# A change to a kernel

A Trainium2 kernel in raw Bass for eight cores. Each change is traced through the code before it is run; then its result is given, and at the end why.

## The inputs

From the reference program:

~~~python
D_MODEL = 1024
BATCH = 32
SEQ = 2048
DEPTH = 1
DEC_BATCH = 32
DEC_SEQ = 16
PAST_LEN = 2048
CHUNK = 64
LRU_WIDTH = D_MODEL // 2
ATTN_WIDTH = D_MODEL - LRU_WIDTH
HEAD_DIM = 64
N_HEADS = ATTN_WIDTH // HEAD_DIM
N_LRU_BLOCKS = 8
LRU_BLOCK = LRU_WIDTH // N_LRU_BLOCKS
CONV_WIDTH = 4
LRU_C = 8.0
LEFT_CHUNKS = 8
BAND = (LEFT_CHUNKS + 1) * CHUNK
MAX_REL = 128
D_FF = ((8 * D_MODEL // 3 + 255) // 256) * 256
IN_COLS = 2 * LRU_WIDTH + 3 * ATTN_WIDTH
EPS = 1e-6
CACHE_ROWS = min(LEFT_CHUNKS * CHUNK, PAST_LEN)
def setup_inputs(seed: int = 0) -> dict:
    key = jax.random.key(seed)
    ks = jax.random.split(key, 24)
    f32 = jnp.float32
    def nrm(k, shape, s):
        return s * jax.random.normal(k, shape, f32)
    u = jax.random.uniform(ks[14], (DEPTH, LRU_WIDTH), f32, 0.9, 0.999)
    s = u ** (1.0 / LRU_C)
    lam = jnp.log(s) - jnp.log1p(-s)
    return {
        'x_prompt': nrm(ks[0], (BATCH, SEQ, D_MODEL), 1.0),
        'x_sample': nrm(ks[1], (DEC_BATCH, DEC_SEQ, D_MODEL), 1.0),
        'state_conv': nrm(ks[2], (DEPTH, DEC_BATCH, CONV_WIDTH - 1, LRU_WIDTH), 1.0),
        'state_lru': nrm(ks[3], (DEPTH, DEC_BATCH, LRU_WIDTH), 0.5),
        'cache_k': nrm(ks[4], (DEPTH, DEC_BATCH, CACHE_ROWS, N_HEADS, HEAD_DIM), 1.0),
        'cache_v': nrm(ks[5], (DEPTH, DEC_BATCH, CACHE_ROWS, N_HEADS, HEAD_DIM), 1.0),
        'norm_mix': 1.0 + nrm(ks[6], (DEPTH, D_MODEL), 0.05),
        'w_in': nrm(ks[7], (DEPTH, D_MODEL, IN_COLS), D_MODEL ** -0.5),
        'conv_w': nrm(ks[8], (DEPTH, CONV_WIDTH, LRU_WIDTH), CONV_WIDTH ** -0.5),
        'conv_b': nrm(ks[9], (DEPTH, LRU_WIDTH), 0.02),
        'lru_wa': nrm(ks[10], (DEPTH, N_LRU_BLOCKS, LRU_BLOCK, LRU_BLOCK), LRU_BLOCK ** -0.5),
        'lru_ba': nrm(ks[11], (DEPTH, LRU_WIDTH), 0.02),
        'lru_wx': nrm(ks[12], (DEPTH, N_LRU_BLOCKS, LRU_BLOCK, LRU_BLOCK), LRU_BLOCK ** -0.5),
        'lru_bx': nrm(ks[13], (DEPTH, LRU_WIDTH), 0.02),
        'lru_lambda': lam,
        'rel_bias': nrm(ks[15], (DEPTH, N_HEADS, 2 * MAX_REL + 1), 0.1),
        'norm_lru_out': 1.0 + nrm(ks[16], (DEPTH, LRU_WIDTH), 0.05),
        'norm_attn_out': 1.0 + nrm(ks[17], (DEPTH, ATTN_WIDTH), 0.05),
        'w_out': nrm(ks[18], (DEPTH, D_MODEL, D_MODEL), D_MODEL ** -0.5),
        'norm_ffn': 1.0 + nrm(ks[19], (DEPTH, D_MODEL), 0.05),
        'w_gate': nrm(ks[20], (DEPTH, D_MODEL, D_FF), D_MODEL ** -0.5),
        'w_up': nrm(ks[21], (DEPTH, D_MODEL, D_FF), D_MODEL ** -0.5),
        'w_down': nrm(ks[22], (DEPTH, D_FF, D_MODEL), D_FF ** -0.5),
        'norm_final': 1.0 + nrm(ks[23], (D_MODEL,), 0.05),
    }
~~~

## The kernel

This version passes the check below. Parts that the changes do not touch are left out, as marked.

~~~python
import numpy as np
from contextlib import ExitStack
import concourse.bass as bass
import concourse.mybir as mybir
from concourse.bass_utils import run_bass_kernel_spmd
F32 = mybir.dt.float32
BF16 = mybir.dt.bfloat16
AF = mybir.ActivationFunctionType
ALU = mybir.AluOpType
D = 1024
LW = 512
DFF = 2816
NF = 22
INC = 2560
EPS = 1e-6
NEG = -30000.0
NCD = dict(allow_slow_non_contiguous=True)
C0 = 0.7978845608028654
C1 = 0.7978845608028654 * 0.044715
B_IN = [0, 1, 2, 3]
B_INV = 4
B_INK = 5
B_OUT = [6, 7]
B_GU = list(range(8, 19))
B_DN = list(range(19, 25))
NBLK = 25
NFW = 5
NMW = 5
NSLOTS = 66
SS1, R1, SS2, R2, SS3, R3, SSA, SL0, RL, SCA = (0, 4, 8, 12, 16, 20, 24, 28, 32, 36)
T1C, T2C, T3C, TAC, TLC, RS, SQL = (40, 44, 48, 52, 56, 60, 68)
IN_ORDER = [8, 9, 10, 11, 12, 13, 14, 15, 0, 1, 4, 5, 2, 3, 6, 7]
def tiles_of(NSEQ, SEQ, NS, DSEQ):
    NT = SEQ // 512
    tiles = []
    for s in range(NSEQ):
        for t in range(NT):
            tiles.append(dict(kind="p", s=s, t=t, nb=4, nr=128, ntok=512, nseg=1, L=512, last=(t == NT - 1),
                              row0=s * SEQ + t * 512, woff=(t % 2) * 512, vblk=[(4 * t + b) % 8 for b in range(4)]))
    tiles.append(dict(kind="s", s=0, t=0, nb=1, nr=NS * DSEQ, ntok=NS * DSEQ, nseg=NS, L=DSEQ, last=True, row0=0,
                      woff=512, vblk=[4]))
    return tiles
def units_of(T, NS):
    out = []
    if T["kind"] == "p":
        for m in range(4):
            for hg in range(2):
                kbs = [kb for kb in range(5) if 4 * T["t"] + m - 4 + kb >= 0]
                out += [(m, hg, kb, kb == kbs[0], kb == kbs[-1]) for kb in kbs]
    else:
        for sq in range(NS):
            for hg in range(2):
                out += [(sq, hg, cb, sq == 0 and cb == 0, False) for cb in range(4)]
        out += [(NS, hg, 4, False, True) for hg in range(2)]
    return out
def rounds_of(T, NS):
    us = units_of(T, NS)
    if T["kind"] == "s":
        return [[i, i + 1] for i in range(0, len(us), 2)] + [[]]
    out = []
    for i, (m, hg, kb, fst, lst) in enumerate(us):
        if fst or len(out[-1]) == 3:
            out.append([])
        out[-1].append(i)
    return out + [[]]
def plan_of(T, NS):
    plan = [[] for _ in range(NSLOTS)]
    def put(s, *step):
        plan[s].append(step)
    for b in range(T["nb"]):
        put(10 + b, "sq1", b)
        put(11 + b, "xs1", b)
        put(12 + b, "t1", b)
    for i, m in enumerate(IN_ORDER[:8]):
        put(16 + i, "in", m)
    for b in range(T["nb"]):
        put(24 + b, "v", b)
        if T["last"]:
            put(24 + b, "k", b)
    for i, m in enumerate(IN_ORDER[8:]):
        put(28 + i, "in", m)
    if T["kind"] == "p":
        for i in range(len(rounds_of(T, NS))):
            put(28 + i, "att", i)
        for m in range(4):
            put(45 if m == 3 else 33 + 4 * m, "sqA", m)
    else:
        for sq in range(NS):
            for half in range(2):
                put(25 + 7 * sq + half, "ckx", sq, half)
                put(26 + 7 * sq + half, "ck", sq, half)
            for i in range(4):
                put((28, 30, 31, 32)[i] + 7 * sq, "att", 4 * sq + i)
            put(29 + 7 * sq, "cv", sq, 0)
            put(30 + 7 * sq, "cv", sq, 1)
        put(54, "att", 4 * NS)
        put(55, "att", 4 * NS + 1)
        put(56, "sqA", 0)
    for pr in range(2):
        for q in range(2):
            c = 2 * pr + q
            put((29, 39)[pr] + q, "conv", c)
            put((30, 40)[pr] + q, "ucb", c)
            put((31, 38)[pr] + q, "gelA", c)
            put((33, 40)[pr] + q, "gelB", c)
            put((34, 41)[pr] + q, "ga", c)
            put((36, 43)[pr], "root", c)
            put((37, 44)[pr] + q, "scan", c)
        put((40, 47)[pr], "ssl", pr)
    put(47, "rl")
    s = 48 if T["kind"] == "p" else 56
    put(s, "sca")
    for b in range(T["nb"]):
        put(s + 1 + b, "yab", b)
        put(s + 2 + b, "tA", b)
        put(s + 3 + b, "o", b, 0)
        put(s + 3 + b, "o", b, 1)
        put(s + 4 + b, "sq2", b)
        put(s + 6 + b, "xs2", b)
        put(s + 7 + b, "t2", b)
    return plan
def build(NSEQ, SEQ, NS, DSEQ=16):
    nc = bass.Bass("TRN2", target_bir_lowering=False)
    dt = lambda n, s, k="ExternalInput", d=F32: nc.dram_tensor(n, s, d, kind=k).ap()
# ... lines 125 to 148 left out
    O = "ExternalOutput"
# ... lines 150 to 160 left out
    ext = dt("ext", [8, 640], "Internal")
    ext2 = dt("ext2", [8, 128, 640], "Internal")
    tiles = tiles_of(NSEQ, SEQ, NS, DSEQ)
    J = len(tiles)
    BLK, UN, GRP, KV, LAST = [0], [0], [0], [0], [0]
    for T in tiles:
        BLK.append(BLK[-1] + T["nb"])
        UN.append(UN[-1] + len(units_of(T, NS)))
        GRP.append(GRP[-1] + (8 if T["kind"] == "p" else 2))
        KV.append(KV[-1] + (2 * T["nb"] if T["last"] else 0))
        LAST.append(LAST[-1] + T["last"])
    units = [units_of(T, NS) for T in tiles]
    rounds = [rounds_of(T, NS) for T in tiles]
    plans = [plan_of(T, NS) for T in tiles]
    mix = lambda p, s: plans[p][s] if p < J else []
    def chunk(j, s):
        return ("gu"[s % 2], s // 2) if s < 2 * NF else ("d", (s - 2 * NF) // 11, (s - 2 * NF) % 11)
    fturn, mturn, xturn, fn, mn, mlast = {}, {}, {}, [0] * 4, [0] * 3, 0
    f_loads, m_loads, now = [], [], 0
    def take_f(key, bank):
        fturn[key] = (bank, fn[bank])
        fn[bank] += 1
    def take_m(key, nbank):
        nonlocal mlast
        mlast = (mlast + 1) % nbank
        mturn[key] = (mlast, mn[mlast])
        mn[mlast] += 1
# ... lines 188 to 210 left out
                nbank = 3 if tiles[p]["kind"] == "p" else 2
# ... lines 212 to 241 left out
        for half in range(2):
# ... lines 243 to 245 left out
    with ExitStack() as es:
        sb = lambda n, s, d=F32: es.enter_context(nc.sbuf_tensor(n, s, d))
        sem = lambda n: es.enter_context(nc.semaphore(n))
        fw = sb("fw", [128, NFW, 2048], BF16)
        mw = sb("mw", [128, NMW, 2048], BF16)
        X = sb("X", [128, 2, 4, D])
# ... lines 252 to 260 left out
        ucb = sb("ucb", [128, 2, 512], BF16)
        y2 = sb("y2", [128, 2, 512], BF16)
        pT = sb("pT", [128, 4, 512], BF16)
        ya = sb("ya", [128, 4, 512])
        yab = sb("yab", [128, 2, 512], BF16)
        xsb = sb("xsb", [128, 2, D], BF16)
        biasT = sb("biasT", [128, 3, 8, 128], BF16)
        biasN = sb("biasN", [64, 8, 64], BF16)
        scr = sb("scr", [128, 2, 512])
        gfin = sb("gfin", [128, D])
        gw = sb("gw", [128, 2, 4, 128], BF16)
        ident = sb("ident", [128, 128], BF16)
        ones = sb("ones", [128, 2], BF16)
# ... lines 274 to 277 left out
        pp = lambda n: es.enter_context(nc.psum_tensor(n, [128, 512], F32))
# ... lines 279 to 281 left out
        CW = lambda j, c: cst[:, j * 4 + c: j * 4 + c + 1]
        CB = lambda c: cst[:, 16 + c: 17 + c]
        HBA = lambda c: cst[:, 20 + c: 21 + c]
        HBX = lambda c: cst[:, 24 + c: 25 + c]
        C8 = lambda c: cst[:, 28 + c: 29 + c]
        HC8 = lambda c: cst[:, 32 + c: 33 + c]
        LAM = cst[:, 36:40]
        EM05 = cst[:, 40:41]
        EP05 = cst[:, 41:42]
        CBH = cst[:, 48:56]
        with ExitStack() as es1:
# ... lines 293 to 295 left out
            identf = scr[:, 0, 0:128]
            E8 = gbuf[0:8, 0:2, :].rearrange("p a c -> p (a c)")[:, 0:640]
            B34 = tmp[:, 0, :, :].rearrange("p a c -> p (a c)").rearrange("p (i h c) -> p i h c", i=2, h=8)
            BNf = scr[0:64, 1, :].rearrange("p (h c) -> p h c", h=8)
            u_misc, u_e0, u_e1, u_e2 = sem("u_misc"), sem("u_e0"), sem("u_e1"), sem("u_e2")
            u_stg, u_wsc = [sem("u_stg0"), sem("u_stg1")], [sem("u_wsc0"), sem("u_wsc1")]
            u_gst, u_mask, u_bn, u_id, u_half, u_lam, u_ext, u_b, u_cvt_act, u_cvt_dve = (
                sem("u_" + n) for n in ("gst", "mask", "bn", "id", "half", "lam", "ext", "b", "cvt_act", "cvt_dve"))
            n_stg = [0, 0]
            on_act = lambda i: i % 5 in (0, 2, 4)
            stg_at, act_at, dve_at, parts = [], [], [], [0]
            for blk in range(NBLK):
                n_stg[blk % 2] += 16 * (2 if blk in B_GU else 1)
                stg_at.append(n_stg[blk % 2])
# ... lines 310 to 362 left out
            def _(sp):
# ... lines 364 to 397 left out
                for blk in range(NBLK):
                    if blk >= 2:
                        sp.wait_ge(u_cvt_act, act_at[blk - 2])
                        sp.wait_ge(u_cvt_dve, dve_at[blk - 2])
                    for dst, src in sources(blk):
                        sp.dma_start(out=dst, in_=src).then_inc(u_stg[blk % 2], 16)
                sp.wait_ge(u_wsc[0], 16 * 13)
                sp.wait_ge(u_wsc[1], 16 * 12)
            N_MISC = 16 * (2 + 2 + 1 + 4 + 1 + 1 + 1 + 16)
            @block.gpsimd
            def _(g):
                g.memset(gst[:], 0.0).then_inc(u_gst, 1)
                g.memset(cst[:, 40:41], -0.5).then_inc(u_half, 1)
                g.memset(cst[:, 41:42], 0.5).then_inc(u_half, 1)
                g.memset(identf[:], 0.0).then_inc(u_id, 1)
                g.wait_ge(u_id, 1)
                g.affine_select(out=identf[:], in_=identf[:], pattern=[[-1, 128]], compare_op=ALU.not_equal, fill=1.0,
                                base=0, channel_multiplier=1).then_inc(u_id, 1)
                g.memset(BNf[:], NEG).then_inc(u_bn, 1)
                g.memset(ones[:], 1.0).then_inc(u_half, 1)
                for blk in range(8):
                    g.memset(vext[:, blk, :, 64:65], 1.0).then_inc(u_half, 1)
                g.memset(qT[:], 0.0).then_inc(u_half, 1)
                g.memset(hprev[:], 0.0).then_inc(u_half, 1)
                g.memset(upre[:], 0.0).then_inc(u_half, 1)
                g.memset(biasT[:, 0, :, :], 0.0).then_inc(u_mask, 1)
                g.wait_ge(u_mask, 1)
                g.memset(biasT[0:64, 0, :, 64:128], NEG).then_inc(u_mask, 1)
                g.wait_ge(u_b, 4)
                g.memset(biasT[64:128, 2, :, 0:64], NEG).then_inc(u_mask, 1)
                for blk in range(NBLK):
                    g.wait_ge(u_cvt_act, act_at[blk])
                    g.wait_ge(u_cvt_dve, dve_at[blk])
                    g.dma_start(out=wsc[blk][:, 0:used(blk)], in_=obf[:, blk % 2, 0:used(blk)]).then_inc(u_wsc[blk % 2], 16)
            @block.vector
            def _(v):
                v.wait_ge(u_misc, N_MISC)
                v.tensor_copy(out=E8[:, 257:640], in_=E8[:, 256:257].to_broadcast([8, 383])).then_inc(u_ext, 1)
                v.tensor_scalar(out=cst[:, 20:28], in0=cst[:, 20:28], scalar1=0.5, scalar2=None, op0=ALU.mult)
                v.tensor_copy(out=gw[:], in_=gst[:])
                v.wait_ge(u_id, 2)
                v.tensor_copy(out=ident[:], in_=identf[:])
                v.wait_ge(u_lam, 2)
                v.tensor_scalar(out=cst[:, 28:32], in0=cst[:, 44:48], scalar1=-8.0, scalar2=None, op0=ALU.mult)
                v.tensor_scalar(out=cst[:, 32:36], in0=cst[:, 44:48], scalar1=-4.0, scalar2=None, op0=ALU.mult)
                v.wait_ge(u_e2, 96)
                for i in range(2):
                    v.tensor_tensor(out=B34[:, i, :, :], in0=B34[:, i, :, :],
                                    in1=CBH.unsqueeze(2).to_broadcast([128, 8, 128]), op=ALU.subtract).then_inc(u_b, 1)
                    v.wait_ge(u_b, 2 * i + 1)
                    v.tensor_scalar(out=biasT[:, 1 + i, :, :], in0=B34[:, i, :, :], scalar1=8.0, scalar2=None,
                                    op0=ALU.mult).then_inc(u_b, 1)
                v.tensor_tensor(out=BNf[:], in0=BNf[:], in1=CBH[0:64, :].unsqueeze(2).to_broadcast([64, 8, 64]),
                                op=ALU.subtract).then_inc(u_b, 1)
                v.wait_ge(u_b, 5)
                v.tensor_scalar(out=biasN[:], in0=BNf[:], scalar1=8.0, scalar2=None, op0=ALU.mult).then_inc(u_b, 1)
                for blk in range(NBLK):
                    v.wait_ge(u_stg[blk % 2], stg_at[blk])
                    if blk >= 2:
                        v.wait_ge(u_wsc[blk % 2], 16 * (blk // 2))
                    for k, (iv, ov, gain) in enumerate(views(blk)):
                        if not on_act(parts[blk] + k):
                            if gain is None:
                                v.tensor_copy(out=ov, in_=iv).then_inc(u_cvt_dve, 1)
                            else:
                                v.tensor_scalar(out=ov, in0=iv, scalar1=gain, scalar2=None,
                                                op0=ALU.mult).then_inc(u_cvt_dve, 1)
            @block.scalar
            def _(a):
                a.wait_ge(u_misc, N_MISC)
                a.activation(out=cst[:, 44:48], in_=LAM, func=AF.Exp, scale=-1.0).then_inc(u_lam, 1)
                a.wait_ge(u_lam, 1)
                a.activation(out=cst[:, 44:48], in_=cst[:, 44:48], func=AF.Ln, bias=1.0).then_inc(u_lam, 1)
                for blk in range(NBLK):
                    a.wait_ge(u_stg[blk % 2], stg_at[blk])
                    if blk >= 2:
                        a.wait_ge(u_wsc[blk % 2], 16 * (blk // 2))
                    for k, (iv, ov, gain) in enumerate(views(blk)):
                        if on_act(parts[blk] + k):
                            a.activation(out=ov, in_=iv, func=AF.Copy,
                                         scale=1.0 if gain is None else gain).then_inc(u_cvt_act, 1)
        block = es.enter_context(nc.Block())
        s_f = [sem("f%d" % i) for i in range(NFW)]
# ... lines 481 to 488 left out
        f_taken = [sem("f_taken%d" % i) for i in range(4)]
        m_filled = [sem("m_filled%d" % i) for i in range(3)]
        m_taken = [sem("m_taken%d" % i) for i in range(3)]
        p_pv, p_dn = sem("p_pv"), sem("p_dn")
        a_sq1, a_ucb, a_gsq, a_e1, a_e2, a_tg, a_sqrt, a_sqA, a_sq2, a_tanh, a_sq3, a_cv = (
            sem("a_" + n) for n in ("sq1", "ucb", "gsq", "e1", "e2", "tg", "sqrt", "sqA", "sq2", "tanh", "sq3", "cv"))
        d_xs1, d_cv, d_iu, d_gl, d_b, d_scan, d_yl, d_rc, d_fin, d_ssl, d_yab, d_xs2, d_y, d_ck = (
            sem("d_" + n) for n in ("xs1", "conv", "iu", "gl", "b", "scan", "yl", "rc", "fin", "ssl", "yab", "xs2", "y", "ck"))
        g_t1, g_r1, g_hist, g_g1, g_g2, g_hp, g_y2, g_rl, g_sql, g_ta, g_sa, g_sca, g_t2, g_r2, g_t3, g_r3, g_z = (
            sem("g_" + n) for n in ("t1", "r1", "hist", "g1", "g2", "hp", "y2", "rl", "sql", "ta", "sa", "sca", "t2",
                                    "r2", "t3", "r3", "z"))
        uv = lambda T, c: upre[:, c, 0:T["nseg"] * (3 + T["L"])].rearrange("p (s l) -> p s l", s=T["nseg"])
        seg = lambda T, V: V.rearrange("p (s l) -> p s l", s=T["nseg"])
        bf8 = lambda bank: psM[bank][:].bitcast(BF16).rearrange("p (k c) -> p k c", k=8)
        bank = lambda key: mturn[key][0]
        fbank = lambda key: fturn[key][0]
        V = lambda T, c, k: tmp[:, c % 2, k - 1, 0:T["ntok"]]
# ... lines 506 to 509 left out
        def wait_filled(e, key):
            e.wait_ge(m_filled[mturn[key][0]], mturn[key][1] + 1)
        def wait_taken(e, key):
            e.wait_ge(m_taken[mturn[key][0]], mturn[key][1] + 1)
        def wait_ffilled(e, key):
            e.wait_ge(f_filled[fturn[key][0]], fturn[key][1] + 1)
        def wait_ftaken(e, key):
            e.wait_ge(f_taken[fturn[key][0]], fturn[key][1] + 1)
        def wait_xsb(e, key):
            i = xturn[key] - 2
            if i >= 0:
                old = xorder[i]
                if old[0] == "n3":
                    e.wait_ge(a_sq3, BLK[old[1]] + old[2] + 1)
                else:
                    wait_filled(e, old)
        @block.tensor
        def _(pe):
            def free(key):
                if mturn[key][1]:
                    pe.wait_ge(m_taken[mturn[key][0]], mturn[key][1])
                return mturn[key][0]
            def f_free(key):
                if fturn[key][1]:
                    pe.wait_ge(f_taken[fturn[key][0]], fturn[key][1])
                return fturn[key][0]
            def f_loaded(*blk):
                pe.wait_ge(s_f[fslot[blk] % NFW], 16 * (fslot[blk] // NFW + 1))
            def m_loaded(*blk):
                pe.wait_ge(s_m[mslot[blk] % NMW], 16 * (mslot[blk] // NMW + 1))
            def transposes(key, signal, at, nr):
                pe.wait_ge(signal, at)
                t = free(key)
                q = xturn[key] % 2
                for k in range(8):
                    i = pe.transpose(out=bf8(t)[:, k, 0:nr], in_=xsb[0:nr, q, k * 128:(k + 1) * 128],
                                     identity=ident[0:nr, 0:nr])
                i.then_inc(m_filled[t], 1)
            def feed_forward(j, s):
                T = tiles[j]
# ... lines 550 to 582 left out
            def project(p, T, m):
                TS = slice(0, T["ntok"])
                if m == IN_ORDER[0]:
                    for b in range(T["nb"]):
                        wait_taken(pe, ("t1", p, b))
                if m % 2 == 0:
                    m_loaded(p, "in", m // 2)
                wv = mw[:, mslot[p, "in", m // 2] % NMW, :].rearrange("p (a k c) -> p a k c", a=2, k=8)
                t = free(("in", p, m))
                for k in range(8):
                    i = pe.matmul(psM[t][:, TS], lhsT=wv[:, m % 2, k, :], rhs=actT[:, k, TS], start=(k == 0), stop=(k == 7))
                i.then_inc(m_filled[t], 1)
            def rows(p, T, which, b):
                nr = T["nr"]
                if b == 0:
                    m_loaded(p, which, 0)
                    m_loaded(p, which, 1)
                t = free((which, p, b))
                for k in range(8):
                    wv = mw[:, mslot[p, which, k // 4] % NMW, :].rearrange("p (k c) -> p k c", k=4)
                    i = pe.matmul(psM[t][0:nr, :], lhsT=actT[:, k, b * 128:b * 128 + nr], rhs=wv[:, k % 4, :],
                                  start=(k == 0), stop=(k == 7))
                i.then_inc(m_filled[t], 1)
            def gates(p, T, c):
                TS = slice(0, T["ntok"])
                pe.wait_ge(a_ucb, 4 * p + c + 1)
                for i in range(2):
                    t = free(("ga", p, c, i))
                    pe.matmul(psM[t][:, TS], lhsT=gw[:, i, c, :], rhs=ucb[:, c % 2, TS], start=True,
                              stop=True).then_inc(m_filled[t], 1)
            def squares(p, T, pr):
                nr = T["nr"]
                pe.wait_ge(g_y2, 4 * p + 2 * pr + 2)
                t = free(("ssl", p, pr))
                for b in range(T["nb"]):
                    for q in range(2):
                        i = pe.matmul(psM[t][0:nr, b:b + 1], lhsT=y2[:, q, b * 128:b * 128 + nr], rhs=ones[:, 0:1],
                                      start=(q == 0), stop=(q == 1), skip_group_check=True)
                i.then_inc(m_filled[t], 1)
            def scores(p, T, u):
                m, hg, kb, _, _ = units[p][u]
                t = free(("s", p, u))
                if T["kind"] == "p":
                    nk, kcol, qs, ncol = 128, ((4 * T["t"] + m - 4 + kb) % 8) * 128, slice(m * 128, (m + 1) * 128), 128
                    kbi = {0: 0, 3: 1, 4: 2}.get(kb)
                    bias = None if kbi is None else biasT[:, kbi, hg * 4:hg * 4 + 4, :]
                elif m < NS:
                    nk, kcol, qs, ncol = 128, kb * 128, slice(m * 16, m * 16 + 16), 16
                    bias = biasT[:, 1, hg * 4:hg * 4 + 4, 0:16] if kb == 3 else None
                else:
                    nk, kcol, qs, ncol = 64, 512, slice(0, 64), 64
                    bias = biasN[:, hg * 4:hg * 4 + 4, :]
                sv = psM[t][:].rearrange("p (j q) -> p j q", j=4)
                for pair in range(2):
                    hp = hg * 2 + pair
# ... lines 638 to 644 left out
            def values(p, T, u):
                m, hg, kb, fst, lst = units[p][u]
                if T["kind"] == "p":
                    nk, w, vb, o = 128, 128, (4 * T["t"] + m - 4 + kb) % 8, psO
                    if fst and GRP[p] + 2 * m + hg:
                        pe.wait_ge(d_fin, GRP[p] + 2 * m + hg)
                else:
                    nk, w, vb, o = 128 if m < NS else 64, 64, kb, (psO, psM[2])[hg]
                    if fst:
                        pe.wait_ge(d_fin, GRP[p])
                        pe.wait_ge(m_taken[2], mn[2])
                    if m < NS:
                        pe.wait_ge(a_cv, 4 * m + kb + 1)
                wait_taken(pe, ("s", p, u))
                ov = o[:, 0:260].rearrange("p (h d) -> p h d", h=4)
                for jj in range(4):
                    i = pe.matmul(ov[0:w, jj, :], lhsT=pT[0:nk, (UN[p] + u) % 4, jj * w:(jj + 1) * w],
                                  rhs=vext[0:nk, vb, hg * 4 + jj, 0:65], start=(fst and jj == 0), stop=(lst and jj == 3),
                                  skip_group_check=True)
                i.then_inc(p_pv, 1)
# ... lines 665 to 679 left out
            def y_transposes(p, T, b):
                nr = T["nr"]
                pe.wait_ge(d_yab, BLK[p] + b + 1)
                t = free(("tA", p, b))
                for hp in range(4):
                    i = pe.transpose(out=bf8(t)[:, hp, 0:nr], in_=yab[0:nr, b % 2, hp * 128:(hp + 1) * 128],
                                     identity=ident[0:nr, 0:nr])
                i.then_inc(m_filled[t], 1)
# ... lines 688 to 701 left out
            for p in range(J + 1):
                for s in range(NSLOTS):
                    if p:
                        feed_forward(p - 1, s)
                    for kind, *a in mix(p, s):
                        T = tiles[p]
# ... lines 708 to 728 left out
        def _(a):
            def feed_forward(j, s):
                ck, TS = chunk(j, s), slice(0, tiles[j]["ntok"])
                if ck[0] == "g":
                    f = ck[1]
                    wait_ffilled(a, ("g", j, f))
                    if NF * j + f >= 2:
                        wait_ftaken(a, ("u", j, f - 2) if f >= 2 else ("u", j - 1, NF + f - 2))
                    a.activation(out=scr[:, f % 2, TS], in_=psF[fbank(("g", j, f))][:, TS], func=AF.Tanh,
                                 scale=0.5).then_inc(a_tanh, 1)
            def square3(j, b):
                nr, q = tiles[j]["nr"], xturn["n3", j, b] % 2
                for half in range(2):
                    wait_ftaken(a, ("d", j, half, b))
                wait_xsb(a, ("n3", j, b))
                a.activation(out=xsb[0:nr, q, :], in_=X[0:nr, j % 2, b, :], func=AF.Square,
                             accum_out=st[0:nr, SS3 + b:SS3 + b + 1]).then_inc(a_sq3, 1)
            def square1(p, T, b):
                nr, q = T["nr"], xturn["t1", p, b] % 2
                a.wait_ge(s_x[b], 16 * (p + 1))
                wait_xsb(a, ("t1", p, b))
                a.activation(out=xsb[0:nr, q, :], in_=X[0:nr, p % 2, b, :], func=AF.Square,
                             accum_out=st[0:nr, SS1 + b:SS1 + b + 1]).then_inc(a_sq1, 1)
            def evict(key, dst, n, nr, b):
                if b % 2 == 0:
                    t = bank(key)
                    wait_filled(a, key)
                    a.activation(out=dst[:, :, b * 128:b * 128 + nr], in_=bf8(t)[:, 0:n, 0:nr],
                                 func=AF.Copy).then_inc(m_taken[t], 1)
# ... lines 758 to 795 left out
            def conv_copy(p, T, c):
                TS = slice(0, T["ntok"])
                a.wait_ge(d_cv, 16 * p + 4 * c + 4)
                if c >= 2:
                    wait_filled(a, ("ga", p, c - 2, 1))
                a.activation(out=ucb[:, c % 2, TS], in_=V(T, c, 4), func=AF.Copy).then_inc(a_ucb, 1)
            def gelu_square(p, T, c):
                TS = slice(0, T["ntok"])
                wait_taken(a, ("in", p, 4 + c))
                if 4 * p + c - 1 > 0:
                    a.wait_ge(d_b, 4 * p + c - 1)
                if T["last"] and c < 2:
                    a.wait_ge(s_kv, 16 * KV[p + 1])
                a.activation(out=V(T, c, 1), in_=gbuf[:, c, TS], func=AF.Square).then_inc(a_gsq, 1)
            def gelu_tanh(p, T, c):
                a.wait_ge(g_g2, 4 * p + c + 1)
                a.activation(out=V(T, c, 1), in_=V(T, c, 1), func=AF.Tanh).then_inc(a_tg, 1)
            def gates(p, T, c):
                TS = slice(0, T["ntok"])
# ... lines 815 to 828 left out
            def root(p, T, c):
                a.wait_ge(a_e2, 4 * p + c + 1)
                a.activation(out=V(T, c, 1), in_=V(T, c, 1), func=AF.Sqrt, bias=0.25, scale=-0.25).then_inc(a_sqrt, 1)
            def cached_keys(p, sq, half):
                t = bank(("ck", p, sq, half))
                wait_filled(a, ("ck", p, sq, half))
                for cbl in range(2):
                    c0 = (2 * half + cbl) * 128
                    i = a.activation(out=kT[:, :, c0:c0 + 128], in_=bf8(t)[:, cbl * 4:cbl * 4 + 4, :], func=AF.Copy)
                i.then_inc(m_taken[t], 1)
            def cached_values(p, sq, half):
                a.wait_ge(s_cv[half], 16 * (sq + 1))
                a.wait_ge(p_pv, UN[p] + 8 * sq)
                for cb in range(2):
                    a.activation(out=vext[:, 2 * half + cb, :, 0:64],
                                 in_=cstV(half)[:, cb, :].rearrange("p (h d) -> p h d", h=8), func=AF.Copy).then_inc(a_cv, 1)
# ... lines 845 to 862 left out
            def square_y(p, T, b):
                nr = T["nr"]
                a.wait_ge(d_fin, GRP[p] + 2 * b + 2)
                if BLK[p] + b >= 1:
                    a.wait_ge(a_sqA, BLK[p] + b)
                a.activation(out=yab[0:nr, b % 2, :], in_=ya[0:nr, b, :], func=AF.Square,
                             accum_out=st[0:nr, SSA + b:SSA + b + 1]).then_inc(a_sqA, 1)
            def square2(p, T, b):
                nr, q = T["nr"], xturn["t2", p, b] % 2
                for half in range(2):
                    wait_taken(a, ("o", p, b, half))
                wait_xsb(a, ("t2", p, b))
                a.activation(out=xsb[0:nr, q, :], in_=X[0:nr, p % 2, b, :], func=AF.Square,
                             accum_out=st[0:nr, SS2 + b:SS2 + b + 1]).then_inc(a_sq2, 1)
            for p in range(J + 2):
                for s in range(NSLOTS):
# ... lines 879 to 882 left out
                    for kind, *x in mix(p, s):
                        T = tiles[p]
# ... lines 885 to 920 left out
        def _(v):
# ... lines 922 to 941 left out
            def final(j, b):
                nr = tiles[j]["nr"]
                v.wait_ge(g_r3, BLK[j] + b + 1)
                v.scalar_tensor_tensor(out=X[0:nr, j % 2, b, :], in0=X[0:nr, j % 2, b, :], scalar=st[0:nr, R3 + b:R3 + b + 1],
                                       in1=gfin[0:nr, :], op0=ALU.mult, op1=ALU.mult).then_inc(d_y, 1)
            def scale(key, rcol, ready, at, done, par, nr, b):
                v.wait_ge(ready, at)
                v.tensor_scalar(out=xsb[0:nr, xturn[key] % 2, :], in0=X[0:nr, par, b, :],
                                scalar1=st[0:nr, rcol + b:rcol + b + 1], scalar2=None, op0=ALU.mult).then_inc(done, 1)
            def evict(key, dst, n, nr, b):
                if b % 2:
                    t = bank(key)
                    wait_filled(v, key)
                    v.tensor_copy(out=dst[:, :, b * 128:b * 128 + nr], in_=bf8(t)[:, 0:n, 0:nr]).then_inc(m_taken[t], 1)
            def conv(p, T, c):
                L = T["L"]
# ... lines 958 to 978 left out
            def gelu(p, T, c):
                TS = slice(0, T["ntok"])
                v.wait_ge(a_tg, 4 * p + c + 1)
                v.scalar_tensor_tensor(out=gbuf[:, c, TS], in0=V(T, c, 1), scalar=1.0, in1=gbuf[:, c, TS], op0=ALU.add,
                                       op1=ALU.mult).then_inc(d_gl, 1)
            def gate(p, T, c):
                wait_taken(v, ("ga", p, c, 1))
                v.wait_ge(d_cv, 16 * p + 4 * c + 4)
                v.scalar_tensor_tensor(out=V(T, c, 2), in0=V(T, c, 2), scalar=1.0, in1=V(T, c, 4), op0=ALU.add,
                                       op1=ALU.mult).then_inc(d_iu, 1)
            def scan(p, T, c):
                TS = slice(0, T["ntok"])
# ... lines 991 to 1001 left out
                i.then_inc(d_scan, 1)
                v.wait_ge(d_scan, 4 * p + c + 1)
                if c == 0:
                    wait_filled(v, ("in", p, IN_ORDER[-1]))
                v.scalar_tensor_tensor(out=actT[:, c, TS], in0=gbuf[:, c, TS], scalar=0.5, in1=V4, op0=ALU.mult,
                                       op1=ALU.mult).then_inc(d_yl, 1)
            def sum_squares(p, T, pr):
                nb, nr, t = T["nb"], T["nr"], bank(("ssl", p, pr))
                wait_filled(v, ("ssl", p, pr))
                if pr == 0:
                    v.tensor_scalar(out=st[0:nr, SL0:SL0 + nb], in0=psM[t][0:nr, 0:nb], scalar1=1.0 / LW, scalar2=EPS,
                                    op0=ALU.mult, op1=ALU.add).then_inc(m_taken[t], 1)
                else:
                    wait_taken(v, ("ssl", p, 0))
                    v.scalar_tensor_tensor(out=st[0:nr, TLC:TLC + nb], in0=psM[t][0:nr, 0:nb], scalar=1.0 / LW,
                                           in1=st[0:nr, SL0:SL0 + nb], op0=ALU.mult, op1=ALU.add).then_inc(m_taken[t], 1)
            def finish(p, T, u):
                m, hg, kb, _, lst = units[p][u]
                if not lst:
                    return
                nq, o, g = (128, psO, GRP[p] + 2 * m + hg) if T["kind"] == "p" else (64, (psO, psM[2])[hg], GRP[p] + hg)
                b = m if T["kind"] == "p" else 0
                ov = o[0:nq, 0:260].rearrange("p (h d) -> p h d", h=4)
                r = st[0:nq, RS + hg * 4:RS + hg * 4 + 4]
                v.wait_ge(p_pv, UN[p] + u + 1)
                v.reciprocal(out=r, in_=ov[:, :, 64]).then_inc(d_rc, 1)
                v.wait_ge(d_rc, g + 1)
                v.tensor_tensor(out=ya[0:nq, b, hg * 256:(hg + 1) * 256].rearrange("p (h d) -> p h d", h=4),
                                in0=ov[:, :, 0:64], in1=r.unsqueeze(2).to_broadcast([nq, 4, 64]),
                                op=ALU.mult).then_inc(d_fin, 1)
            def scale_y(p, T, b):
                nr = T["nr"]
                v.wait_ge(g_sca, p + 1)
                if b >= 2:
                    wait_filled(v, ("tA", p, b - 2))
                v.tensor_scalar(out=yab[0:nr, b % 2, :], in0=ya[0:nr, b, :], scalar1=st[0:nr, SCA + b:SCA + b + 1],
                                scalar2=None, op0=ALU.mult).then_inc(d_yab, 1)
            def residual(p, T, b, half):
                nr, t = T["nr"], bank(("o", p, b, half))
                xh = X[0:nr, p % 2, b, half * 512:(half + 1) * 512]
                wait_filled(v, ("o", p, b, half))
                v.scalar_tensor_tensor(out=xh, in0=psM[t][0:nr, :], scalar=st[0:nr, RL + b:RL + b + 1], in1=xh,
                                       op0=ALU.mult, op1=ALU.add).then_inc(m_taken[t], 1)
            def cached_keys(p, sq, half):
                q = xturn["ck", p, sq, half] % 2
                v.wait_ge(s_ck[half], 16 * (sq + 1))
                wait_xsb(v, ("ck", p, sq, half))
                v.tensor_copy(out=xsb[:, q, :].rearrange("p (cb f) -> p cb f", cb=2), in_=cstK(half)).then_inc(d_ck, 1)
            for p in range(J + 2):
                for s in range(NSLOTS):
# ... lines 1052 to 1055 left out
                    for kind, *x in mix(p, s):
                        T = tiles[p]
# ... lines 1058 to 1067 left out
                        elif kind == "scan":
                            scan(p, T, x[0])
                        elif kind == "ssl":
                            sum_squares(p, T, x[0])
                        elif kind == "ckx":
                            cached_keys(p, x[0], x[1])
                        elif kind == "att" and x[0]:
                            for u in rounds[p][x[0] - 1]:
                                finish(p, T, u)
                        elif kind == "yab":
                            scale_y(p, T, x[0])
                        elif kind == "tA":
                            evict(("tA", p, x[0]), actT[:, 4:8, :], 4, T["nr"], x[0])
                        elif kind == "o":
                            residual(p, T, x[0], x[1])
# ... lines 1083 to 1087 left out
        def _(g):
            def rsqrt(nr, ss, tc, rc, ready, at, mid, done):
                g.wait_ge(ready, at)
                g.tensor_scalar(out=st[0:nr, tc:tc + 1], in0=st[0:nr, ss:ss + 1], scalar1=1.0 / D, scalar2=EPS, op0=ALU.mult,
                                op1=ALU.add).then_inc(mid, 1)
                g.wait_ge(mid, at)
                g.tensor_tensor(out=st[0:nr, rc:rc + 1], in0=st[0:nr, tc:tc + 1], in1=EM05[0:nr, :], op=ALU.pow).then_inc(done, 1)
            def store(j, b):
                T = tiles[j]
                nr, r0 = T["nr"], T["row0"] + b * 128
                g.wait_ge(d_y, BLK[j] + b + 1)
                g.dma_start(out=(y_prompt if T["kind"] == "p" else y_sample)[r0:r0 + nr, :],
                            in_=X[0:nr, j % 2, b, :]).then_inc(s_y[b], 16)
# ... lines 1101 to 1115 left out
            def rows(p, T, which, b):
                if T["last"]:
                    nr = T["nr"]
                    wait_taken(g, (which, p, b))
                    if T["kind"] == "p":
                        dst = (prompt_v if which == "v" else prompt_k)[T["s"]][b * 128:(b + 1) * 128, :]
                    else:
                        dst = (sample_v if which == "v" else sample_k)[:, :]
                    g.dma_start(out=dst, in_=kvst(which, b, nr)).then_inc(s_kv, 16)
            def gelu_poly(p, T, c):
                V1 = V(T, c, 1)
                g.wait_ge(a_gsq, 4 * p + c + 1)
                g.tensor_scalar(out=V1, in0=V1, scalar1=C1, scalar2=C0, op0=ALU.mult, op1=ALU.add).then_inc(g_g1, 1)
                g.wait_ge(g_g1, 4 * p + c + 1)
                g.tensor_tensor(out=V1, in0=V1, in1=gbuf[:, c, 0:T["ntok"]], op=ALU.mult).then_inc(g_g2, 1)
            def after_scan(p, T, c):
                TS, nseg, L = slice(0, T["ntok"]), T["nseg"], T["L"]
                V4 = V(T, c, 4)
                g.wait_ge(d_scan, 4 * p + c + 1)
                if T["last"]:
                    for sg in range(nseg):
                        dst = (prompt_lru[T["s"]] if T["kind"] == "p" else sample_lru[sg])[c * 128:(c + 1) * 128]
                        g.dma_start(out=dst.rearrange("(p o) -> p o", o=1), in_=seg(T, V4)[:, sg, L - 1:L],
                                    **NCD).then_inc(s_lru[c], 16)
                    g.memset(hprev[:, c, 0:1], 0.0).then_inc(g_hp, 1)
                else:
                    g.tensor_copy(out=hprev[:, c, 0:1], in_=V4[:, T["ntok"] - 1:T["ntok"]]).then_inc(g_hp, 1)
                g.wait_ge(d_yl, 4 * p + c + 1)
                if c >= 2:
                    wait_filled(g, ("ssl", p, 0))
                elif p:
                    wait_filled(g, ("ssl", p - 1, 1))
                g.tensor_tensor(out=y2[:, c % 2, TS], in0=actT[:, c, TS], in1=actT[:, c, TS], op=ALU.mult).then_inc(g_y2, 1)
            def lru_scale(p, T):
                nb, nr = T["nb"], T["nr"]
                wait_taken(g, ("ssl", p, 1))
                g.tensor_tensor(out=st[0:nr, RL:RL + nb], in0=st[0:nr, TLC:TLC + nb],
                                in1=EM05[0:nr, :].to_broadcast([nr, nb]), op=ALU.pow).then_inc(g_rl, 1)
                g.tensor_tensor(out=st[0:nr, SQL:SQL + nb], in0=st[0:nr, TLC:TLC + nb],
                                in1=EP05[0:nr, :].to_broadcast([nr, nb]), op=ALU.pow).then_inc(g_sql, 1)
            def attention_scale(p, T):
                nb, nr = T["nb"], T["nr"]
                g.wait_ge(a_sqA, BLK[p] + nb)
                g.tensor_scalar(out=st[0:nr, TAC:TAC + nb], in0=st[0:nr, SSA:SSA + nb], scalar1=1.0 / LW, scalar2=EPS,
                                op0=ALU.mult, op1=ALU.add).then_inc(g_ta, 1)
                g.wait_ge(g_ta, p + 1)
                g.tensor_tensor(out=st[0:nr, SCA:SCA + nb], in0=st[0:nr, TAC:TAC + nb],
                                in1=EM05[0:nr, :].to_broadcast([nr, nb]), op=ALU.pow).then_inc(g_sa, 1)
                g.wait_ge(g_sa, p + 1)
                g.wait_ge(g_sql, p + 1)
                g.tensor_tensor(out=st[0:nr, SCA:SCA + nb], in0=st[0:nr, SCA:SCA + nb], in1=st[0:nr, SQL:SQL + nb],
                                op=ALU.mult).then_inc(g_sca, 1)
            def clear(p, u):
                U = UN[p] + u
                g.wait_ge(p_pv, U - 3)
                g.memset(pT[:, U % 4, 0:256], 0.0).then_inc(g_z, 1)
            for p in range(J + 2):
                for s in range(NSLOTS):
                    if p >= 2 and s < tiles[p - 2]["nb"]:
# ... lines 1175 to 1178 left out
                    for kind, *x in mix(p, s):
                        T = tiles[p]
# ... lines 1181 to 1186 left out
                        elif kind == "gelA":
                            gelu_poly(p, T, x[0])
                        elif kind == "scan":
                            after_scan(p, T, x[0])
                        elif kind == "rl":
                            lru_scale(p, T)
                        elif kind == "att" and T["kind"] == "s":
                            for u in rounds[p][x[0]]:
                                if units[p][u][0] < NS:
                                    clear(p, u)
                        elif kind == "sca":
                            attention_scale(p, T)
                        elif kind == "sq2":
                            rsqrt(T["nr"], SS2 + x[0], T2C + x[0], R2 + x[0], a_sq2, BLK[p] + x[0] + 1, g_t2, g_r2)
            n_p = LAST[J - 1]
# ... lines 1202 to 1207 left out
        def _(sp):
            for what, *x in order:
# ... lines 1210 to 1233 left out
                elif what == "x":
                    p, b = x
                    T = tiles[p]
# ... lines 1237 to 1271 left out
_CACHE = {}
def kernel(**inputs):
    NC = 8
    B, SEQ, _ = inputs["x_prompt"].shape
    DB, DSEQ, _ = inputs["x_sample"].shape
    NSEQ = B // NC
    NS = DB // NC
# ... lines 1279 to 1299 left out
    R = res.results
# ... lines 1301 to 1313 left out
~~~

## The check

Each version is built for the chip and then run in the instruction-level simulator with its race detector on. The run must end, and the outputs must be finite and agree with the reference within bounds. A version can fail by a data race, a semaphore race, a deadlock, NaN or inf, wrong values, a read of memory that it has not written, or a refusal by the build. The simulator fills memory that was never written with NaN and refuses most reads of bytes that still belong to an earlier tile.

## Change 1, to the kernel above

~~~diff
--- before.py
+++ after.py
@@ -172,6 +172,13 @@
     units = [units_of(T, NS) for T in tiles]
     rounds = [rounds_of(T, NS) for T in tiles]
     plans = [plan_of(T, NS) for T in tiles]
+    biased, masked = {}, {}
+    for p, T in enumerate(tiles):
+        for u, unit in enumerate(units[p]):
+            if T["kind"] == "p" and unit[2] in (3, 4):
+                biased[p, u] = len(biased)
+            if T["kind"] == "p" and unit[2] in (0, 4):
+                masked[p, u] = len(masked)
     mix = lambda p, s: plans[p][s] if p < J else []
     def chunk(j, s):
         return ("gu"[s % 2], s // 2) if s < 2 * NF else ("d", (s - 2 * NF) // 11, (s - 2 * NF) % 11)
@@ -264,7 +271,8 @@
         ya = sb("ya", [128, 4, 512])
         yab = sb("yab", [128, 2, 512], BF16)
         xsb = sb("xsb", [128, 2, D], BF16)
-        biasT = sb("biasT", [128, 3, 8, 128], BF16)
+        biasT = sb("biasT", [128, 8, 128], BF16)
+        expB = sb("expB", [128, 2, 8, 128], BF16)
         biasN = sb("biasN", [64, 8, 64], BF16)
         scr = sb("scr", [128, 2, 512])
         gfin = sb("gfin", [128, D])
@@ -299,8 +307,8 @@
             BNf = scr[0:64, 1, :].rearrange("p (h c) -> p h c", h=8)
             u_misc, u_e0, u_e1, u_e2 = sem("u_misc"), sem("u_e0"), sem("u_e1"), sem("u_e2")
             u_stg, u_wsc = [sem("u_stg0"), sem("u_stg1")], [sem("u_wsc0"), sem("u_wsc1")]
-            u_gst, u_mask, u_bn, u_id, u_half, u_lam, u_ext, u_b, u_cvt_act, u_cvt_dve = (
-                sem("u_" + n) for n in ("gst", "mask", "bn", "id", "half", "lam", "ext", "b", "cvt_act", "cvt_dve"))
+            u_gst, u_bn, u_id, u_half, u_lam, u_ext, u_b, u_cvt_act, u_cvt_dve, u_eb = (
+                sem("u_" + n) for n in ("gst", "bn", "id", "half", "lam", "ext", "b", "cvt_act", "cvt_dve", "eb"))
             n_stg = [0, 0]
             on_act = lambda i: i % 5 in (0, 2, 4)
             stg_at, act_at, dve_at, parts = [], [], [], [0]
@@ -420,11 +428,6 @@
                 g.memset(qT[:], 0.0).then_inc(u_half, 1)
                 g.memset(hprev[:], 0.0).then_inc(u_half, 1)
                 g.memset(upre[:], 0.0).then_inc(u_half, 1)
-                g.memset(biasT[:, 0, :, :], 0.0).then_inc(u_mask, 1)
-                g.wait_ge(u_mask, 1)
-                g.memset(biasT[0:64, 0, :, 64:128], NEG).then_inc(u_mask, 1)
-                g.wait_ge(u_b, 4)
-                g.memset(biasT[64:128, 2, :, 0:64], NEG).then_inc(u_mask, 1)
                 for blk in range(NBLK):
                     g.wait_ge(u_cvt_act, act_at[blk])
                     g.wait_ge(u_cvt_dve, dve_at[blk])
@@ -444,12 +447,10 @@
                 for i in range(2):
                     v.tensor_tensor(out=B34[:, i, :, :], in0=B34[:, i, :, :],
                                     in1=CBH.unsqueeze(2).to_broadcast([128, 8, 128]), op=ALU.subtract).then_inc(u_b, 1)
-                    v.wait_ge(u_b, 2 * i + 1)
-                    v.tensor_scalar(out=biasT[:, 1 + i, :, :], in0=B34[:, i, :, :], scalar1=8.0, scalar2=None,
-                                    op0=ALU.mult).then_inc(u_b, 1)
                 v.tensor_tensor(out=BNf[:], in0=BNf[:], in1=CBH[0:64, :].unsqueeze(2).to_broadcast([64, 8, 64]),
                                 op=ALU.subtract).then_inc(u_b, 1)
-                v.wait_ge(u_b, 5)
+                v.wait_ge(u_b, 3)
+                v.tensor_scalar(out=biasT[:], in0=B34[:, 0, :, :], scalar1=8.0, scalar2=None, op0=ALU.mult).then_inc(u_b, 1)
                 v.tensor_scalar(out=biasN[:], in0=BNf[:], scalar1=8.0, scalar2=None, op0=ALU.mult).then_inc(u_b, 1)
                 for blk in range(NBLK):
                     v.wait_ge(u_stg[blk % 2], stg_at[blk])
@@ -469,6 +470,10 @@
                 a.wait_ge(u_lam, 1)
                 a.activation(out=cst[:, 44:48], in_=cst[:, 44:48], func=AF.Ln, bias=1.0).then_inc(u_lam, 1)
                 for blk in range(NBLK):
+                    if blk == 4:
+                        a.wait_ge(u_b, 2)
+                        for i in range(2):
+                            a.activation(out=expB[:, i, :, :], in_=B34[:, i, :, :], func=AF.Exp).then_inc(u_eb, 1)
                     a.wait_ge(u_stg[blk % 2], stg_at[blk])
                     if blk >= 2:
                         a.wait_ge(u_wsc[blk % 2], 16 * (blk // 2))
@@ -492,11 +497,11 @@
         p_pv, p_dn = sem("p_pv"), sem("p_dn")
         a_sq1, a_ucb, a_gsq, a_e1, a_e2, a_tg, a_sqrt, a_sqA, a_sq2, a_tanh, a_sq3, a_cv = (
             sem("a_" + n) for n in ("sq1", "ucb", "gsq", "e1", "e2", "tg", "sqrt", "sqA", "sq2", "tanh", "sq3", "cv"))
-        d_xs1, d_cv, d_iu, d_gl, d_b, d_scan, d_yl, d_rc, d_fin, d_ssl, d_yab, d_xs2, d_y, d_ck = (
-            sem("d_" + n) for n in ("xs1", "conv", "iu", "gl", "b", "scan", "yl", "rc", "fin", "ssl", "yab", "xs2", "y", "ck"))
-        g_t1, g_r1, g_hist, g_g1, g_g2, g_hp, g_y2, g_rl, g_sql, g_ta, g_sa, g_sca, g_t2, g_r2, g_t3, g_r3, g_z = (
+        d_xs1, d_cv, d_iu, d_gl, d_b, d_scan, d_yl, d_rc, d_fin, d_ssl, d_yab, d_xs2, d_y, d_ck, d_mask = (
+            sem("d_" + n) for n in ("xs1", "conv", "iu", "gl", "b", "scan", "yl", "rc", "fin", "ssl", "yab", "xs2", "y", "ck", "mask"))
+        g_t1, g_r1, g_hist, g_g1, g_g2, g_hp, g_y2, g_rl, g_sql, g_ta, g_sa, g_sca, g_t2, g_r2, g_t3, g_r3, g_z, g_eb = (
             sem("g_" + n) for n in ("t1", "r1", "hist", "g1", "g2", "hp", "y2", "rl", "sql", "ta", "sa", "sca", "t2",
-                                    "r2", "t3", "r3", "z"))
+                                    "r2", "t3", "r3", "z", "eb"))
         uv = lambda T, c: upre[:, c, 0:T["nseg"] * (3 + T["L"])].rearrange("p (s l) -> p s l", s=T["nseg"])
         seg = lambda T, V: V.rearrange("p (s l) -> p s l", s=T["nseg"])
         bf8 = lambda bank: psM[bank][:].bitcast(BF16).rearrange("p (k c) -> p k c", k=8)
@@ -624,11 +629,10 @@
                 t = free(("s", p, u))
                 if T["kind"] == "p":
                     nk, kcol, qs, ncol = 128, ((4 * T["t"] + m - 4 + kb) % 8) * 128, slice(m * 128, (m + 1) * 128), 128
-                    kbi = {0: 0, 3: 1, 4: 2}.get(kb)
-                    bias = None if kbi is None else biasT[:, kbi, hg * 4:hg * 4 + 4, :]
+                    bias = None
                 elif m < NS:
                     nk, kcol, qs, ncol = 128, kb * 128, slice(m * 16, m * 16 + 16), 16
-                    bias = biasT[:, 1, hg * 4:hg * 4 + 4, 0:16] if kb == 3 else None
+                    bias = biasT[:, hg * 4:hg * 4 + 4, 0:16] if kb == 3 else None
                 else:
                     nk, kcol, qs, ncol = 64, 512, slice(0, 64), 64
                     bias = biasN[:, hg * 4:hg * 4 + 4, :]
@@ -655,7 +659,12 @@
                         pe.wait_ge(m_taken[2], mn[2])
                     if m < NS:
                         pe.wait_ge(a_cv, 4 * m + kb + 1)
-                wait_taken(pe, ("s", p, u))
+                if (p, u) in biased:
+                    pe.wait_ge(g_eb, biased[p, u] + 1)
+                elif (p, u) in masked:
+                    pe.wait_ge(d_mask, masked[p, u] + 1)
+                else:
+                    wait_taken(pe, ("s", p, u))
                 ov = o[:, 0:260].rearrange("p (h d) -> p h d", h=4)
                 for jj in range(4):
                     i = pe.matmul(ov[0:w, jj, :], lhsT=pT[0:nk, (UN[p] + u) % 4, jj * w:(jj + 1) * w],
@@ -1029,6 +1038,11 @@
                 v.tensor_tensor(out=ya[0:nq, b, hg * 256:(hg + 1) * 256].rearrange("p (h d) -> p h d", h=4),
                                 in0=ov[:, :, 0:64], in1=r.unsqueeze(2).to_broadcast([nq, 4, 64]),
                                 op=ALU.mult).then_inc(d_fin, 1)
+            def mask(p, u):
+                pu = pT[:, (UN[p] + u) % 4, :].rearrange("p (j q) -> p j q", j=4)
+                wait_taken(v, ("s", p, u))
+                pu = pu[0:64, :, 64:128] if units[p][u][2] == 0 else pu[64:128, :, 0:64]
+                v.memset(pu, 0.0).then_inc(d_mask, 1)
             def scale_y(p, T, b):
                 nr = T["nr"]
                 v.wait_ge(g_sca, p + 1)
@@ -1071,9 +1085,13 @@
                             sum_squares(p, T, x[0])
                         elif kind == "ckx":
                             cached_keys(p, x[0], x[1])
-                        elif kind == "att" and x[0]:
-                            for u in rounds[p][x[0] - 1]:
-                                finish(p, T, u)
+                        elif kind == "att":
+                            if x[0]:
+                                for u in rounds[p][x[0] - 1]:
+                                    finish(p, T, u)
+                            for u in rounds[p][x[0]]:
+                                if (p, u) in masked:
+                                    mask(p, u)
                         elif kind == "yab":
                             scale_y(p, T, x[0])
                         elif kind == "tA":
@@ -1165,6 +1183,15 @@
                 g.wait_ge(g_sql, p + 1)
                 g.tensor_tensor(out=st[0:nr, SCA:SCA + nb], in0=st[0:nr, SCA:SCA + nb], in1=st[0:nr, SQL:SQL + nb],
                                 op=ALU.mult).then_inc(g_sca, 1)
+            def biases(p, u):
+                _, hg, kb, _, _ = units[p][u]
+                pu = pT[:, (UN[p] + u) % 4, :].rearrange("p (j q) -> p j q", j=4)
+                if kb == 3:
+                    wait_taken(g, ("s", p, u))
+                    g.tensor_tensor(out=pu, in0=pu, in1=expB[:, 0, hg * 4:hg * 4 + 4, :], op=ALU.mult).then_inc(g_eb, 1)
+                elif kb == 4:
+                    g.wait_ge(d_mask, masked[p, u] + 1)
+                    g.tensor_tensor(out=pu, in0=pu, in1=expB[:, 1, hg * 4:hg * 4 + 4, :], op=ALU.mult).then_inc(g_eb, 1)
             def clear(p, u):
                 U = UN[p] + u
                 g.wait_ge(p_pv, U - 3)
@@ -1190,9 +1217,11 @@
                             after_scan(p, T, x[0])
                         elif kind == "rl":
                             lru_scale(p, T)
-                        elif kind == "att" and T["kind"] == "s":
+                        elif kind == "att":
                             for u in rounds[p][x[0]]:
-                                if units[p][u][0] < NS:
+                                if (p, u) in biased:
+                                    biases(p, u)
+                                elif T["kind"] == "s" and units[p][u][0] < NS:
                                     clear(p, u)
                         elif kind == "sca":
                             attention_scale(p, T)
~~~

### Trace

1. Hunks in order.
 - Build scope: new dicts `biased` (prompt units with kb 3 or 4) and `masked` (kb 0 or 4), numbered in (p, u) order.
 - `biasT` shrinks from [128,3,8,128] to [128,8,128]; new `expB` [128,2,8,128], both BF16.
 - Setup semaphores: `u_mask` goes, `u_eb` comes.
 - Pool setup: three `biasT` memsets and their waits go.
 - Vector setup: new order of the `u_b` increments; `biasT` comes from `B34[:, 0]`, unmasked.
 - Scalar setup: at blk 4, two Exp activations from `B34` to `expB`.
 - Main block: new semaphores `d_mask`, `g_eb`.
 - `scores`: prompt bias is None; the sample uses the narrower `biasT`.
 - `values`: the wait before reading `pT` depends on the unit.
 - Vector: `mask` zeroes a quarter of a `pT` slot; the `att` dispatch now includes round 0.
 - Pool: `biases` multiplies a `pT` slot by `expB`; its `att` dispatch now includes prompt tiles.

2. Numbering. `biased[p, u] = len(biased)` evaluates the length before it inserts, so numbers start at 0 and a wait for number + 1 is right. For t=0, m=0, kbs is [4]: one unit per hg, in both dicts, so numbers 0 and 1 in each. For m=1, kbs is [3, 4]. For t=1, m=0, kbs is 0..4: kb 0 is masked only, 1 and 2 are in neither, 3 is biased only, 4 is in both. `p`, `T`, `u` are names of `build`, but the printed engine loops and helpers bind their own.

3. Space and semaphores. The old `biasT` took 3·8·128·2 = 6144 bytes per partition. The new pair takes 2048 + 4096 = 6144. The sum is unchanged. Setup semaphores stay at the same number and the main block gains two, against the 256 the Trainium skill gives per core in its overview page, of which some are reserved; the printed lists are below that.

4. Setup counts. Vector increments of `u_b` are now: B34[0] subtract 1, B34[1] subtract 2, BNf subtract 3, biasT 4, biasN 5. `v.wait_ge(u_b, 3)` covers the sources of both following scales. Scalar's `a.wait_ge(u_b, 2)` covers both B34 subtracts, since the Vector queue is strict FIFO per the skill and one engine alone makes the increments. The removed `g.wait_ge(u_b, 4)` went with its only consumer, the removed memset. Could a hidden setup line still use `u_mask`? Lines 310 to 362 and 364 to 397 are left out; the printed uses are all removed.

5. Could the wait at blk 4 close a cycle? Scalar waits for Vector's subtracts. Vector needs `u_misc`, `u_id` 2, `u_lam` 2 and `u_e2` 96 before them. `u_lam` is complete before Scalar's loop, and `u_id` comes from Pool before its store loop. The lines raising `u_e2` are left out, but the printed weight loop on SP follows that gap. None of these needs Scalar's blk 4. The exponentials read `B34`, which is in `tmp`; Vector's biasT scale only reads it as well. The main block is a separate `nc.Block()` after this one, so `tmp`'s next writers follow the setup block.

6. Does `expB` hold the right thing? Formerly a score got 8·(bias − CBH) before the exponential; an Exp of (bias − CBH) as a factor matches if the left-out exponential scales by 1/8, which the factor 8 implies. `expB[:, 0]` replaces old index 1 (kb 3), `expB[:, 1]` old index 2 (kb 4). B34 values come from 0.1-sized biases, so Exp is finite and near 1. The BF16 rounding of a factor is of the size of `pT`'s own rounding.

7. Masks. Old kb 0 put NEG on `[0:64, ..., 64:128]`, and old kb 4 on `[64:128, ..., 0:64]`. `mask` uses `pu[0:64, :, 64:128]` for kb 0 and `pu[64:128, :, 0:64]` otherwise. Keys are partitions and queries the last dimension, as in `lhsT=pT[..., jj*w:(jj+1)*w]` with w=128. Four heads of 128 fill the 512 columns. The denominator is column 64 of `vext`, summed from the same masked `pT`, so normalisation agrees. For kb 4, Pool multiplies after the memset: zero times a finite factor stays zero.

8. Operands. Vector memset into BF16 SBUF starts at partition 0 or 64, with no inputs, so the quadrant clause for two SBUF inputs does not arise. Pool's `tensor_tensor` reads `pT` and `expB`, both SBUF, shapes [128,4,128] each; no PSUM is involved. The in-place output has the same pattern as in0, so each Pool core reads and writes its own partitions.

9. Order on a `pT` slot, unit t=1, m=0, hg=0. UN[1] for t=0: 1+2+3+4 = 10 kbs, times two hg = 20. Units u=0..4 use slots 0,1,2,3,0.
 - u=0 (kb 0): Vector waits `wait_taken(("s",1,0))`, memsets, `d_mask`; PE waits `d_mask`.
 - u=3 (kb 3): Pool waits `wait_taken`, multiplies, `g_eb`; PE waits `g_eb`.
 - u=4 (kb 4): Vector waits taken and memsets; Pool waits `d_mask`; PE waits `g_eb`.
 Each chain is transitive from the activation that frees the score bank. The left-out exponential should be the one that increments `m_taken` after writing `pT`; the old `wait_taken` in `values`, the sole guard of that read, shows it.

10. Reuse of a slot: the next exponential into it must follow PE's read. The left-out exponential's wait is not printed; `clear` waits `p_pv >= U - 3`. PE's read now follows `g_eb` or `d_mask`, so anything ordered after `p_pv` is ordered after the Vector and Pool writes too. On the sample tile no unit is in either dict, and `clear` keeps its wait, as does `wait_taken` in `values`.

11. Counter order. Vector calls `mask` by p, then round, then unit; `rounds_of` pushes indices ascending and loses none. Pool does the same. So the k-th increment belongs to number k-1. Each semaphore has one incrementing engine; Pool's next instruction may start on a core early, but a count rises only when all eight cores have finished, and each core goes in order, so counts stay in order.

12. Deadlock. Does mask(i) on Vector block something that exp(i) needs? At `att` i, Vector first runs finish(i−1), needing values(i−1), then mask(i), needing exp(i). If PE does scores(i) and values(i−1) in that slot, as finish's lag suggests, exp(i) needs scores(i) and `p_pv` of unit U−4. With rounds of at most 3 and 4 slots, U−4 is never in round i, so it is in i−1 or earlier. values(i−1) needs `g_eb` and `d_mask` of round i−1, both issued at `att` i−1. No edge points forward.

13. First trip: round 0 at slot 28. Vector has no finish, then mask(0,0) waits exp of unit 0; Pool waits `d_mask` 1; PE's values for it come with the next `att`. Last trip at t≥1: 16 rounds plus an empty one, slots 28..44; the empty round has no masks and its finish serves round 15. `sqA` for m=3 at 45 follows.

14. Pool and Vector now stall earlier in a slot. Whoever depends on them: `gelu_tanh` at slot 33 needs `g_g2` from slot 31; `squares` at 40 needs `g_y2` from slots 37 and 38; `scale_y` needs `sca`. In `plan_of`, `att` is put before the conv, gelu and scan steps, so a stall only waits for work at that or earlier plan positions. Scalar's gelu square at slot 31 comes after its `att` there. Scores banks are freed by Scalar, before the stall. No cycle appears in printed lines.

15. `scores` with bias None was already taken for kb 1 and 2, so the left-out matmul flags handle it. The sample's `biasT[:, hg*4:hg*4+4, 0:16]` holds the former index 1.

16. Weighing: no fault found. The riskiest access is Pool's in-place multiply of the kb 4 slot after two other writers; `g.wait_ge(d_mask, masked[p, u] + 1)` before it and `pe.wait_ge(g_eb, biased[p, u] + 1)` after it close it. What remains is the left-out dispatch on PE and Scalar, which could hold a cycle. The forecast is a pass.

Verdict before the run: it passes the check (chance of passing: 83 in 100).

### Result

The version passed the check. It also gave the right result on a Trainium2 chip.

## Why change 1 passed

A near version failed with a data race:

~~~text
RaceCondition: Serialization hazard (Pool instruction with Q7 core 0 writing SBUF partitions 64-79 then Pool instruction with Q7 core 4 writing SBUF partitions 64-79): the earlier instruction is Pool instruction #59 and engine Pool is only synchronized with Pool instructions through #58 when the current instruction issues; two Q7 cores both reading, or both writing, the same 16 SBUF partitions at the same time can corrupt data and hang the Pool engine (seen on trn2 hardware). Make the Pool engine wait for the earlier instruction's completion before it issues the current one.
Earlier instruction:
[cut]
~~~

From that version to this one (the hunks that bear on the fault; one other is left out):

~~~diff
--- before.py
+++ after.py
@@ -173,9 +173,11 @@
     rounds = [rounds_of(T, NS) for T in tiles]
     plans = [plan_of(T, NS) for T in tiles]
-    biased = {}
+    biased, masked = {}, {}
     for p, T in enumerate(tiles):
         for u, unit in enumerate(units[p]):
-            if T["kind"] == "p" and unit[2] in (0, 3, 4):
+            if T["kind"] == "p" and unit[2] in (3, 4):
                 biased[p, u] = len(biased)
+            if T["kind"] == "p" and unit[2] in (0, 4):
+                masked[p, u] = len(masked)
     mix = lambda p, s: plans[p][s] if p < J else []
     def chunk(j, s):
@@ -660,4 +662,6 @@
                 if (p, u) in biased:
                     pe.wait_ge(g_eb, biased[p, u] + 1)
+                elif (p, u) in masked:
+                    pe.wait_ge(d_mask, masked[p, u] + 1)
                 else:
                     wait_taken(pe, ("s", p, u))
@@ -1035,4 +1039,9 @@
                                 in0=ov[:, :, 0:64], in1=r.unsqueeze(2).to_broadcast([nq, 4, 64]),
                                 op=ALU.mult).then_inc(d_fin, 1)
+            def mask(p, u):
+                pu = pT[:, (UN[p] + u) % 4, :].rearrange("p (j q) -> p j q", j=4)
+                wait_taken(v, ("s", p, u))
+                pu = pu[0:64, :, 64:128] if units[p][u][2] == 0 else pu[64:128, :, 0:64]
+                v.memset(pu, 0.0).then_inc(d_mask, 1)
             def scale_y(p, T, b):
                 nr = T["nr"]
@@ -1077,7 +1086,11 @@
                         elif kind == "ckx":
                             cached_keys(p, x[0], x[1])
-                        elif kind == "att" and x[0]:
-                            for u in rounds[p][x[0] - 1]:
-                                finish(p, T, u)
+                        elif kind == "att":
+                            if x[0]:
+                                for u in rounds[p][x[0] - 1]:
+                                    finish(p, T, u)
+                            for u in rounds[p][x[0]]:
+                                if (p, u) in masked:
+                                    mask(p, u)
                         elif kind == "yab":
                             scale_y(p, T, x[0])
@@ -1174,13 +1187,10 @@
                 _, hg, kb, _, _ = units[p][u]
                 pu = pT[:, (UN[p] + u) % 4, :].rearrange("p (j q) -> p j q", j=4)
-                wait_taken(g, ("s", p, u))
-                if kb == 0:
-                    g.memset(pu[0:64, :, 64:128], 0.0).then_inc(g_eb, 1)
-                elif kb == 3:
+                if kb == 3:
+                    wait_taken(g, ("s", p, u))
                     g.tensor_tensor(out=pu, in0=pu, in1=expB[:, 0, hg * 4:hg * 4 + 4, :], op=ALU.mult).then_inc(g_eb, 1)
-                else:
-                    g.tensor_tensor(out=pu, in0=pu, in1=expB[:, 1, hg * 4:hg * 4 + 4, :], op=ALU.mult).then_inc(g_ex, 1)
-                    g.wait_ge(g_ex, sum(units[q][w][2] == 4 for q, w in biased if (q, w) <= (p, u)))
-                    g.memset(pu[64:128, :, 0:64], 0.0).then_inc(g_eb, 1)
+                elif kb == 4:
+                    g.wait_ge(d_mask, masked[p, u] + 1)
+                    g.tensor_tensor(out=pu, in0=pu, in1=expB[:, 1, hg * 4:hg * 4 + 4, :], op=ALU.mult).then_inc(g_eb, 1)
             def clear(p, u):
                 U = UN[p] + u
~~~

The riskiest place is zeroing half the partitions of a `pT` slot on Pool. The rule comes from the message: two Q7 cores may not write the same 16 partitions without Pool first waiting for the earlier instruction. Cores are counted from the operand's start partition.

In the near version the kb 4 branch ended with `g.memset(pu[64:128, :, 0:64], 0.0)`, so core 0 wrote partitions 64-79. A following Pool operation over 128 partitions from 0 puts core 4 there; the bytes may belong to another slot. The wait on `g_ex` ordered the multiply before the memset, but nothing made Pool wait after it. The memset is the only printed Pool compute instruction of that version whose operand starts at partition 64, so it is the message's core 0 writing 64-79, its #59; the wait on `g_ex` just before it accounts for "synchronized ... through #58". The later instruction is not named.

Here `v.memset(pu, 0.0).then_inc(d_mask, 1)` does both masks on Vector. In `biases` Pool keeps only multiplies over all partitions from 0, and its other printed compute also starts at partition 0, so each core stays on its partitions. `g.wait_ge(d_mask, masked[p, u] + 1)` orders mask before multiply, and `g_eb` orders the multiply before PE's read. Masking first is sound, because zero times a finite factor is zero.

The original setup's `g.memset(biasT[64:128, 2, :, 0:64], NEG)` followed `g.wait_ge(u_mask, 1)`, which covered the earlier memset of all partitions, and no Pool compute is printed after it in that block.

The trace in hindsight. Steps 9 and 11 decided it: every chain from the exponential through `d_mask` and `g_eb` to PE is ordered and counted correctly. Step 8 came near the real risk with "each Pool core reads and writes its own partitions", but compared only the operands of one instruction. It did not say that both multiplies start at partition 0, nor compare neighbouring Pool instructions, which is where the near version broke.

Steps 6, 9, 10, 12 and 14 leaned on left-out lines: the exponential's scale, its `m_taken` increment and slot wait, and the PE and Scalar order. The pass settles, for this run, that these give no deadlock and no wrong values.

To carry over. When a Pool instruction is added on a partition range that does not start at 0, compare its core-to-partition map, counted from that start, with the Pool instructions before and after it, and look for a Pool wait between them even where the bytes differ.
